# Draining the expert-value accumulators bank by bank, shared between the scalar and vector engines

A Trainium2 kernel in raw Bass, reviewed for correctness before it was run.

## The reference

~~~python
import math
import jax, jax.numpy as jnp
from jax import lax
import numpy as np
D_MODEL = 2048
BATCH = 1
SEQ = 256
DEPTH = 1
DN_HEADS = 8
DN_DK = 128
DN_DV = 128
CONV_W = 4
RET_HEADS = 8
RET_DK = 64
RET_DV = 128
CHUNK = 64
ROPE_BASE = 10000.0
N_KEYS = 128
N_EXPERTS = N_KEYS * N_KEYS
PK_HEADS = 8
PK_DQ = 256
PK_TOPK = 16
TOK_BLOCK = 128
PLE_DIM = 256
EPS = 1e-6
DN_QK = DN_HEADS * DN_DK
DN_V = DN_HEADS * DN_DV
CONV_CH = 2 * DN_QK + DN_V
RET_QK = RET_HEADS * RET_DK
RET_V = RET_HEADS * RET_DV
D_MIX = DN_V + RET_V
SPLIT_SIZES = (CONV_CH, DN_V, DN_HEADS, DN_HEADS, RET_QK, RET_QK, RET_V, RET_V)
IN_COLS = CONV_CH + DN_V + 2 * DN_HEADS + 2 * RET_QK + 2 * RET_V
kernel_name = "hybrid_deltanet_retention_peer_block"
def rms_norm(x, w):
    xf = x.astype(jnp.float32)
    y = xf * lax.rsqrt(jnp.mean(xf * xf, axis=-1, keepdims=True) + EPS)
    return (y * w.astype(jnp.float32)).astype(x.dtype)
def l2norm(x):
    return x * lax.rsqrt(jnp.sum(x * x, axis=-1, keepdims=True) + EPS)
def causal_conv_silu(x, w):
    s = x.shape[1]
    xp = jnp.pad(x, ((0, 0), (CONV_W - 1, 0), (0, 0)))
    y = sum(xp[:, j:j + s, :] * w[:, j] for j in range(CONV_W))
    return jax.nn.silu(y)
def rotary(x, positions):
    half = x.shape[-1] // 2
    inv_freq = ROPE_BASE ** (-jnp.arange(half, dtype=jnp.float32) / half)
    ang = positions.astype(jnp.float32)[..., None] * inv_freq
    cos = jnp.cos(ang)[:, :, None, :]
    sin = jnp.sin(ang)[:, :, None, :]
    x1, x2 = x[..., :half], x[..., half:]
    return jnp.concatenate([x1 * cos - x2 * sin, x1 * sin + x2 * cos], axis=-1)
def _chunks(t, n):
    b, _, h = t.shape[:3]
    t = t.reshape((b, n, CHUNK, h) + t.shape[3:])
    return jnp.moveaxis(t, 3, 1)
def _unchunk(t):
    b, h, n, c = t.shape[:4]
    return jnp.moveaxis(t, 1, 3).reshape((b, n * c, h) + t.shape[4:])
def gated_delta_rule(q, k, v, g, beta):
    b, s, h, dk = q.shape
    dv = v.shape[-1]
    n = s // CHUNK
    q, k, v, g, beta = (_chunks(t, n) for t in (q, k, v, g, beta))
    g = jnp.cumsum(g, axis=-1)
    causal = jnp.tril(jnp.ones((CHUNK, CHUNK), dtype=bool))
    strict = jnp.tril(jnp.ones((CHUNK, CHUNK), dtype=bool), -1)
    decay = jnp.exp(jnp.where(causal, g[..., :, None] - g[..., None, :], -jnp.inf))
    k_beta = k * beta[..., None]
    kk = jnp.einsum('bhncd,bhnmd->bhncm', k_beta, k) * decay
    a_mat = jnp.where(strict, kk, 0.0) + jnp.eye(CHUNK, dtype=q.dtype)
    rhs = jnp.concatenate([v * beta[..., None], k_beta * jnp.exp(g)[..., None]], axis=-1)
    sol = lax.linalg.triangular_solve(a_mat, rhs, left_side=True, lower=True, unit_diagonal=True)
    u, w = sol[..., :dv], sol[..., dv:]
    attn = jnp.einsum('bhncd,bhnmd->bhncm', q, k) * decay
    def step(state, xs):
        q_c, k_c, u_c, w_c, g_c, attn_c = xs
        v_new = u_c - jnp.einsum('bhck,bhkv->bhcv', w_c, state)
        o_c = (jnp.einsum('bhck,bhkv->bhcv', q_c * jnp.exp(g_c)[..., None], state)
               + jnp.einsum('bhcm,bhmv->bhcv', attn_c, v_new))
        g_end = g_c[..., -1:]
        state = (state * jnp.exp(g_end)[..., None]
                 + jnp.einsum('bhck,bhcv->bhkv', k_c * jnp.exp(g_end - g_c)[..., None], v_new))
        return state, o_c
    state0 = jnp.zeros((b, h, dk, dv), q.dtype)
    xs = tuple(jnp.moveaxis(t, 2, 0) for t in (q, k, u, w, g, attn))
    _, out = lax.scan(step, state0, xs)
    return _unchunk(jnp.moveaxis(out, 0, 2))
def retention_chunked(q, k, v):
    b, s, h, dk = q.shape
    dv = v.shape[-1]
    n = s // CHUNK
    q, k, v = (_chunks(t, n) for t in (q, k, v))
    log_gamma = jnp.log1p(-jnp.exp2(-5.0 - jnp.arange(RET_HEADS, dtype=jnp.float32)))
    pos = jnp.arange(CHUNK, dtype=jnp.float32)
    rel = pos[:, None] - pos[None, :]
    d_mat = jnp.exp(jnp.where(rel >= 0, rel * log_gamma[:, None, None], -jnp.inf))
    attn = jnp.einsum('bhncd,bhnmd->bhncm', q, k) * d_mat[None, :, None]
    inner = jnp.einsum('bhncm,bhnmv->bhncv', attn, v)
    xi = jnp.exp((pos + 1.0) * log_gamma[:, None])[None, :, :, None]
    zeta = jnp.exp((CHUNK - 1.0 - pos) * log_gamma[:, None])[None, :, :, None]
    chunk_decay = jnp.exp(CHUNK * log_gamma)[None, :, None, None]
    def step(state, xs):
        q_c, k_c, v_c = xs
        cross = jnp.einsum('bhck,bhkv->bhcv', q_c, state) * xi
        state = state * chunk_decay + jnp.einsum('bhck,bhcv->bhkv', k_c * zeta, v_c)
        return state, cross
    state0 = jnp.zeros((b, h, dk, dv), q.dtype)
    xs = tuple(jnp.moveaxis(t, 2, 0) for t in (q, k, v))
    _, cross = lax.scan(step, state0, xs)
    return _unchunk(inner + jnp.moveaxis(cross, 0, 2))
def peer(xn, w_pq, sub_keys, expert_u, expert_v):
    b, s, d = xn.shape
    t = b * s
    xt = xn.reshape(t, d)
    q = (xt @ w_pq).reshape(t, PK_HEADS, 2, PK_DQ // 2)
    scores = jnp.einsum('thpc,hpnc->thpn', q, sub_keys).astype(jnp.float32)
    s1, i1 = lax.top_k(scores[:, :, 0], PK_TOPK)
    s2, i2 = lax.top_k(scores[:, :, 1], PK_TOPK)
    cand_s = (s1[..., :, None] + s2[..., None, :]).reshape(t, PK_HEADS, PK_TOPK * PK_TOPK)
    cand_i = (i1[..., :, None] * N_KEYS + i2[..., None, :]).reshape(t, PK_HEADS, PK_TOPK * PK_TOPK)
    top_s, sel = lax.top_k(cand_s, PK_TOPK)
    idx = jnp.take_along_axis(cand_i, sel, axis=-1)
    gates = jax.nn.softmax(top_s, axis=-1)
    nb = t // TOK_BLOCK
    idx = idx.reshape(nb, TOK_BLOCK, PK_HEADS * PK_TOPK)
    gates = gates.reshape(nb, TOK_BLOCK, PK_HEADS * PK_TOPK)
    xb = xt.reshape(nb, TOK_BLOCK, d)
    def block(args):
        x_blk, i_blk, g_blk = args
        pre = jnp.einsum('tkd,td->tk', expert_u[i_blk], x_blk).astype(jnp.float32)
        act = jax.nn.gelu(pre, approximate=False) * g_blk
        return jnp.einsum('tk,tkd->td', act.astype(x_blk.dtype), expert_v[i_blk])
    out = lax.map(block, (xb, idx, gates))
    return out.reshape(b, s, d)
def setup_inputs(seed: int = 0) -> dict:
    key = jax.random.key(seed)
    ks = jax.random.split(key, 24)
    f32 = jnp.float32
    def nrm(k, shape, scale):
        return jax.random.normal(k, shape, f32) * scale
    def gain(k, shape):
        return 1.0 + 0.02 * jax.random.normal(k, shape, f32)
    L = DEPTH
    x = nrm(ks[0], (BATCH, SEQ, D_MODEL), 1.0)
    p = nrm(ks[1], (L, BATCH, SEQ, PLE_DIM), 1.0)
    positions = (jax.random.randint(ks[2], (BATCH, 1), 0, 1024, dtype=jnp.int32)
                 + jnp.arange(SEQ, dtype=jnp.int32)[None, :])
    norm_mix = gain(ks[3], (L, D_MODEL))
    w_in = nrm(ks[4], (L, D_MODEL, IN_COLS), D_MODEL ** -0.5)
    conv_w = nrm(ks[5], (L, CONV_CH, CONV_W), CONV_W ** -0.5)
    a_log = jnp.log(jax.random.uniform(ks[6], (L, DN_HEADS), f32, 1.0, 16.0))
    dt = jnp.exp(jax.random.uniform(ks[7], (L, DN_HEADS), f32, math.log(1e-3), math.log(1e-1)))
    dt_bias = dt + jnp.log(-jnp.expm1(-dt))
    dn_norm = gain(ks[8], (L, DN_DV))
    ret_gn_w = gain(ks[9], (L, RET_V))
    ret_gn_b = nrm(ks[10], (L, RET_V), 0.02)
    w_out = nrm(ks[11], (L, D_MIX, D_MODEL), D_MIX ** -0.5)
    norm_ffn = gain(ks[12], (L, D_MODEL))
    w_pq = nrm(ks[13], (L, D_MODEL, PK_HEADS * PK_DQ), D_MODEL ** -0.5)
    sub_keys = nrm(ks[14], (L, PK_HEADS, 2, N_KEYS, PK_DQ // 2), (PK_DQ // 2) ** -0.5)
    expert_u = nrm(ks[15], (L, N_EXPERTS, D_MODEL), D_MODEL ** -0.5)
    expert_v = nrm(ks[16], (L, N_EXPERTS, D_MODEL), PK_HEADS ** -0.5)
    norm_ple = gain(ks[17], (L, D_MODEL))
    w_ple_gate = nrm(ks[18], (L, D_MODEL, D_MODEL), D_MODEL ** -0.5)
    w_ple_proj = nrm(ks[19], (L, PLE_DIM, D_MODEL), PLE_DIM ** -0.5)
    norm_final = gain(ks[20], (D_MODEL,))
    return {"x": x, "p": p, "positions": positions, "norm_mix": norm_mix, "w_in": w_in,
            "conv_w": conv_w, "a_log": a_log, "dt_bias": dt_bias, "dn_norm": dn_norm,
            "ret_gn_w": ret_gn_w, "ret_gn_b": ret_gn_b, "w_out": w_out, "norm_ffn": norm_ffn,
            "w_pq": w_pq, "sub_keys": sub_keys, "expert_u": expert_u, "expert_v": expert_v,
            "norm_ple": norm_ple, "w_ple_gate": w_ple_gate, "w_ple_proj": w_ple_proj,
            "norm_final": norm_final}
def reference(x, p, positions, norm_mix, w_in, conv_w, a_log, dt_bias, dn_norm, ret_gn_w, ret_gn_b,
              w_out, norm_ffn, w_pq, sub_keys, expert_u, expert_v, norm_ple, w_ple_gate, w_ple_proj,
              norm_final):
    f32 = jnp.float32
    b, s, _ = x.shape
    splits = [int(c) for c in np.cumsum(SPLIT_SIZES)[:-1]]
    h = x
    for i in range(DEPTH):
        hn = rms_norm(h, norm_mix[i])
        proj = jnp.einsum('bsd,dc->bsc', hn, w_in[i]).astype(f32)
        conv_in, dn_z, dn_a, dn_b, r_q, r_k, r_v, r_g = jnp.split(proj, splits, axis=-1)
        qkv = causal_conv_silu(conv_in, conv_w[i].astype(f32))
        dq, dk, dv = jnp.split(qkv, [DN_QK, 2 * DN_QK], axis=-1)
        dq = l2norm(dq.reshape(b, s, DN_HEADS, DN_DK)) * (DN_DK ** -0.5)
        dk = l2norm(dk.reshape(b, s, DN_HEADS, DN_DK))
        dv = dv.reshape(b, s, DN_HEADS, DN_DV)
        beta = jax.nn.sigmoid(dn_b)
        g = -jnp.exp(a_log[i].astype(f32)) * jax.nn.softplus(dn_a + dt_bias[i].astype(f32))
        o_dn = gated_delta_rule(dq, dk, dv, g, beta)
        o_dn = rms_norm(o_dn, dn_norm[i]) * jax.nn.silu(dn_z.reshape(b, s, DN_HEADS, DN_DV))
        o_dn = o_dn.reshape(b, s, DN_V)
        rq = rotary(r_q.reshape(b, s, RET_HEADS, RET_DK), positions)
        rk = rotary(r_k.reshape(b, s, RET_HEADS, RET_DK), positions) * (RET_DK ** -0.5)
        rv = r_v.reshape(b, s, RET_HEADS, RET_DV)
        o_r = retention_chunked(rq, rk, rv)
        mu = jnp.mean(o_r, axis=-1, keepdims=True)
        var = jnp.mean(jnp.square(o_r - mu), axis=-1, keepdims=True)
        o_r = ((o_r - mu) * lax.rsqrt(var + EPS)).reshape(b, s, RET_V)
        o_r = (o_r * ret_gn_w[i].astype(f32) + ret_gn_b[i].astype(f32)) * jax.nn.silu(r_g)
        mixed = jnp.concatenate([o_dn, o_r], axis=-1).astype(h.dtype)
        h = h + jnp.einsum('bsc,cd->bsd', mixed, w_out[i])
        hn = rms_norm(h, norm_ffn[i])
        h = h + peer(hn, w_pq[i], sub_keys[i], expert_u[i], expert_v[i])
        gate = jax.nn.sigmoid((rms_norm(h, norm_ple[i]) @ w_ple_gate[i]).astype(f32))
        ple = (p[i] @ w_ple_proj[i]).astype(f32)
        h = h + (gate * ple).astype(h.dtype)
    return rms_norm(h, norm_final)
_drawn_inputs = setup_inputs
def setup_inputs(seed=0):
    import zlib
    import numpy as np
    out = dict(_drawn_inputs(seed))
    spreads = {}
    factors = {'dn_norm': 11.183,
     'ret_gn_w': 11.174,
     'ret_gn_b': 11.436,
     'norm_ffn': 7.489,
     'norm_ple': 64.0,
     'norm_final': 8.27}
    for name, (base, spread) in spreads.items():
        noise = np.random.default_rng([zlib.crc32(name.encode()), seed]).standard_normal(out[name].shape)
        drawn = base * np.exp(spread * noise) if base else spread * noise
        out[name] = __import__('jax').numpy.asarray(drawn.astype(out[name].dtype))
    for name, factor in factors.items():
        out[name] = (out[name] * factor).astype(out[name].dtype)
    return out
~~~

## The kernel before

This version passed the check below.

Parts that the change does not touch are left out, as marked.

~~~python
from contextlib import ExitStack
import numpy as np
import concourse.bass as bass
from concourse import mybir
F32 = mybir.dt.float32
F32R = mybir.dt.float32r
BF16 = mybir.dt.bfloat16
I32 = mybir.dt.int32
U32 = mybir.dt.uint32
ALU = mybir.AluOpType
ACT = mybir.ActivationFunctionType
AX_X = mybir.AxisListType.X
ds = bass.ds
P = 128
SEQ = 256
TB = SEQ // P
D = 2048
DC = D // P
DN_HEADS, DK = 8, 128
RET_HEADS, RET_DK, RET_DV = 8, 64, 128
HALF = RET_DK // 2
CONV_CH = 3 * DN_HEADS * DK
CONV_W = 4
N_KEYS = 128
PK_HEADS = 8
TOPK = 16
PLE = 256
ALL_CONSTS = 16 * 7
EPS = 1e-6
MASKED = -1e30
LOWEST = -3.0e38
UNIT_TILES = 12
WEIGH_UNITS = 2
WEIGHINGS = TB * PK_HEADS // WEIGH_UNITS
GATE_TILES = 4
WEIGH_TILES = WEIGH_UNITS * UNIT_TILES + GATE_TILES
WEIGH_ROUNDS = WEIGH_TILES // 4
LAST_WEIGH = WEIGH_TILES * (WEIGHINGS - 1) + GATE_TILES
SPREAD = 512
G_CHUNKS = 4
G_BLOCKS = N_KEYS // G_CHUNKS
TWO_PI = 6.283185307179586
TWO_PI_PARTS = (6.28125, 0.001934051513671875, 1.2556659146142806e-06)
PI_BELOW = 3.1415925
ROUNDER = 12582912.0
HEAD_ORDER = (0, 2, 1, 3)
LEVELS = 7
SECOND_ORDER = ((0, 4, 4), (4, 8, -4), (8, G_BLOCKS, 0))
SQUARE_LEVELS = 4
U_BANK = 6
TILE = 1024
RAW = 4
SPLIT = 2
CONV_CHUNKS = CONV_CH // P
RQK_CHUNKS = 2 * RET_HEADS * RET_DK // P
IN_CHUNKS = CONV_CHUNKS + RQK_CHUNKS
ROW_GROUPS = 6
T_ROW = 2 * IN_CHUNKS
FEW = 32
MANY = SEQ - FEW
FEW_GROUPS = P // FEW
FEW_STEPS = PK_HEADS * TOPK // FEW_GROUPS
FEW_FROM = P - FEW
AHEAD = 2
FEW_SLOTS = 4
AB_ROUND = IN_CHUNKS // 2 - 2
T_OUT = T_ROW + 8 * ROW_GROUPS
T_PQ = T_OUT + 8 * D // 512
PQ_CHUNKS = PK_HEADS * 2
T_U = T_PQ + 2 * PQ_CHUNKS
CHUNKS = N_KEYS
T_V = T_U + 2 * CHUNKS
T_PLE = T_V + 2 * CHUNKS
T_GATE = T_PLE + 4
T_END = T_GATE + 8 * D // 512
TAKEN_OUT = IN_CHUNKS + ROW_GROUPS + D // 512 - 1
TAKEN_H0 = TAKEN_OUT + PQ_CHUNKS + TB
TAKEN_H = TAKEN_H0 + TB
TAKEN_PLE = TAKEN_H + 4
C_IDENT, C_IOTA, C_INVF = 0, 128, 256
C_TOKEN = 257
C_KEEP = 259
C_LEVEL = 0
C_NEGA = C_LEVEL + LEVELS * P
C_NEGD = C_NEGA + P
C_RETD = C_NEGD + P
C_MIX = C_RETD + RET_HEADS * 3 * P
# ... lines 88 to 110 left out
def build(nc, x, w_in_cols, w_in_rows, w_ab, w_out, w_pq, expert_u, expert_v, u_table, v_table, w_gate, w_ple, p_t,
          positions, norm_ffn, keep_c, mix_c, norm_cols, conv_cols, sub_keys_t, ab_cols, dn_norm, ret_gn_w,
          ret_gn_b, norm_final, out, h_spill, gate_map, few_picks, few_scales):
    with ExitStack() as ctx:
        def sb(name, shape, dt=F32):
            return ctx.enter_context(nc.sbuf_tensor(name, shape, dt))
        def sem(name):
            return ctx.enter_context(nc.semaphore(name))
# ... lines 119 to 138 left out
        ps = ctx.enter_context(nc.psum_tensor("ps", [P, 8, 512], F32))
# ... lines 140 to 185 left out
        def hold(eng, name, s, value):
            eng.wait_ge(s, value)
            eng.sem_inc(held[name], 1)
        def load_tile(sp, n, slot, src, first=False):
            if not first:
                sp.wait_ge(lo_ready, n - RAW + 1)
            sp.dma_start(raw[:, slot, :], src).then_inc(weights_landed[slot], 16)
        def round_tile(act, n, slot, use, turn, first=False):
            act.wait_ge(weights_landed[slot], 16 * turn + 16)
            if not first:
                act.wait_ge(hi_used, n - SPLIT + 1)
                act.wait_ge(lo_ready, n - SPLIT + 1)
            act.activation(hi[:, use, :], raw[:, slot, :], ACT.Copy).then_inc(hi_ready, 1)
        def rest_tile(dve, n, slot, use, first=False):
            dve.wait_ge(hi_ready, n + 1)
            if not first:
                dve.wait_ge(lo_used, n - SPLIT + 1)
            dve.tensor_tensor(lo[:, use, :], raw[:, slot, :], hi[:, use, :].bitcast(F32),
                              ALU.subtract).then_inc(lo_ready, 1)
        def tile_at(base, i, per, k):
            assert base % RAW == 0 and per % RAW == 0
            return (base + k + per * i, (base + k) % RAW, (base + k) % SPLIT,
                    (base + k) // RAW + (per // RAW) * i)
        def pair_tile(pe, n, use, k, out_ap, turn=None, tokens=SEQ):
            def first_tokens(x):
                return x if tokens == SEQ else x.rearrange("p (h t) -> p h t", h=2)[:, :, 0:tokens]
            pe.wait_ge(hi_ready, n + 1)
            for d8 in range(8):
                d = 8 * k + d8
                if turn is not None:
                    wait_turned(pe, turn, d, 1)
                mm = pe.matmul(first_tokens(out_ap), hi[:, use, d8 * P:(d8 + 1) * P], first_tokens(act_pair[:, d, :]),
                               start=(d == 0), stop=False)
            mm.then_inc(hi_used, 1)
            pe.wait_ge(lo_ready, n + 1)
            for d8 in range(8):
                mm = pe.matmul(out_ap[:, 0:tokens], lo[:, use, d8 * P:(d8 + 1) * P], act_hi[:, 8 * k + d8, 0:tokens],
                               start=False, stop=(k == 1 and d8 == 7))
            mm.then_inc(lo_used, 1)
        def both_halves(bank):
            return ps[:, bank, :].rearrange("p (h t) -> p t h", h=2)
        def row_tile(pe, n, use, k, outs, last=7, turn=None, first_d=0):
            pe.wait_ge(hi_ready, n + 1)
            for tb in range(TB):
                for k2 in range(2):
# ... lines 231 to 234 left out
                    mm = pe.matmul(outs[tb], act_lo[:, first_d + d, t], w, start=False, stop=False)
            mm.then_inc(hi_used, 1)
            pe.wait_ge(lo_ready, n + 1)
            for tb in range(TB):
                for k2 in range(2):
                    mm = pe.matmul(outs[tb], act_hi[:, first_d + 2 * k + k2, tb * P:tb * P + P],
                                   lo[:, use, k2 * 512:(k2 + 1) * 512], start=False,
                                   stop=(k == last and k2 == 1))
            mm.then_inc(lo_used, 1)
        squares_summed, mean_ready, root_ready = sem("squares_summed"), sem("mean_ready"), sem("root_ready")
        diag_ready, turned, act_hi_ready, act_lo_ready = (sem("diag_ready"), sem("turned"), sem("act_hi_ready"),
# ... lines 246 to 304 left out
        def wait_turned(pe, turn, d, banks):
            pe.wait_ge(act_lo_ready, DC * turn + (max(d + 1, 8) if turn == 3 else max(d + 1, 2 * banks)))
        squares_out = region(8192, TB, D)
        taken, ab_copied, selector_ready = sem("taken"), sem("ab_copied"), sem("selector_ready")
# ... lines 309 to 381 left out
        few_part = keep[:, C_IOTA:C_IOTA + 2 * FEW_STEPS]
        x_few, few_rows = region(CHUNKS * MANY, D), region(CHUNKS * SEQ - D, D)
        few_sum = x_few
        few_slots = [few_rows[:, 0:TILE], few_rows[:, TILE:D], region(4608, TILE), region(4608 + TILE, TILE)]
        v_cols = [small[:, 0:8 * MANY].rearrange("p (b t) -> p b t", b=8), region(CHUNKS * MANY - 2048, 8, MANY)]
        selector_few = region(16384, P)
        ids_f = region(23600 + 64, 2, PK_HEADS, TOPK)
# ... lines 389 to 392 left out
        final = region(24576, TB, D)
        keys_landed, scores_done, scores_ready = sem("keys_landed"), sem("scores_done"), sem("scores_ready")
        expert_bank, gates_in, gates_exp, gates_ready = (sem("expert_bank"), sem("gates_in"), sem("gates_exp"),
                                                         sem("gates_ready"))
        pre_ready, zeros_ready, map_cleared, gates_placed = sem("pre_ready"), sem("zeros_ready"), sem("map_cleared"), [sem(f"gates_placed{b}") for b in range(TB)]
        map_landed, gated = [sem(f"map_landed{b}") for b in range(2)], sem("gated")
        stage_hi_ready, stage_lo_ready = sem("stage_hi_ready"), sem("stage_lo_ready")
        h_back, p_landed, final_landed = sem("h_back"), sem("p_landed"), sem("final_landed")
        sigmoid_ready, out_ready, out_stored = (sem("sigmoid_ready"), [sem(f"out_ready{b}") for b in range(TB)],
                                                sem("out_stored"))
        p_hi_ready, p_lo_ready, weighted, scale_ready = (sem("p_hi_ready"), sem("p_lo_ready"), sem("weighted"),
                                                         sem("scale_ready"))
        gate_scale_ready = sem("gate_scale_ready")
        few_scaled, ids_ready, few_written, few_read = (sem("few_scaled"), sem("ids_ready"), sem("few_written"),
                                                        sem("few_read"))
        few_rows_in, x_few_ready, few_landed = sem("few_rows_in"), sem("x_few_ready"), [sem(f"few_landed{b}") for b in range(FEW_SLOTS)]
        scales_written = sem("scales_written")
        few_done, few_pre, few_gelu = sem("few_done"), sem("few_pre"), sem("few_gelu")
        v_taken, rows_done, selector_few_ready = sem("v_taken"), sem("rows_done"), sem("selector_few_ready")
        psg = ps[:].rearrange("p b (j n) -> p b j n", j=4)
        ps2 = ps[:].rearrange("p (b c) n -> p b (c n)", c=2)
        spread = ps[:, 4:8, :].rearrange("p b (c t) -> p (b c) t", c=2)
        qkv2 = region(8192, 8, 512)
        neg_a = mixc[:, C_NEGA:C_NEGA + P].unsqueeze(1)
        neg_d = mixc[:, C_NEGD:C_NEGD + P].unsqueeze(1)
        level_mask = mixc[:, 0:LEVELS * P].rearrange("p (l n) -> p l n", l=LEVELS)
        ret_decay = mixc[:, C_RETD:].rearrange("p (h n) -> p h n", h=RET_HEADS)
        one_c, eps_c = one[:, 0:1], one[:, 1:2]
        trig_k, trig_p = region(6144, SEQ), region(6400, SEQ)
        def channel(what, g, j):
            b = g // 2
            return qkv[:, 8 * what + 4 * (g % 2) + j, b * P:(b + 1) * P]
        def half_of(x, level, odd):
            return x.rearrange("p (b o w) -> p b o w", o=2, w=1 << level)[:, :, odd]
        def halves_of(x, level, odd):
            return x.rearrange("p j (b o w) -> p j b o w", o=2, w=1 << level)[:, :, :, odd]
        def change(g):
# ... lines 430 to 434 left out
        def rotate(eng, at, x):
# ... lines 436 to 438 left out
            eng.drain()
            eng.tensor_tensor(t1, x1, sin_b if x else cos_b, ALU.mult)
            eng.tensor_tensor(t2, x2, cos_b if x else sin_b, ALU.mult)
            eng.drain()
# ... lines 443 to 445 left out
        def take_ple(dve, g):
            dve.wait_ge(lo_used, T_PLE + g + 1)
            dve.tensor_copy(ple[:, :, 512 * g:512 * (g + 1)],
                            ps[:, 2 - 2 * (g % 2):4 - 2 * (g % 2), :]).then_inc(taken, 1)
# ... lines 450 to 455 left out
        def _(sp):
# ... lines 457 to 471 left out
            sp.dma_start(gate_map.rearrange("(p a f) o -> p a (f o)", p=P, f=SPREAD),
                         zeros.unsqueeze(1).broadcast_to([P, CHUNKS * MANY // SPREAD, SPREAD])).then_inc(map_cleared, 16)
            stream(T_OUT, w_out, 0, (T_PQ - T_OUT) // RAW)
            stream(T_PQ, w_pq, 0, (T_U - T_PQ) // RAW)
# ... lines 476 to 506 left out
        def _(act):
# ... lines 508 to 543 left out
            act.wait_ge(consts_landed, ALL_CONSTS)
            act.activation(ab_part(0), ab_w[:, 0:8], ACT.Copy).then_inc(ab_hi_ready, 1)
            with act.Fori(CONV_CHUNKS // 2 + 1, AB_ROUND + 1) as i:
                chunk_round(0, i, lambda i, c: None)
            act.wait_ge(ab_used, 1)
            act.activation(ab_part(0), ab_w[:, 8:16], ACT.Copy).then_inc(ab_hi_ready, 1)
            with act.Fori(AB_ROUND + 1, IN_CHUNKS // 2) as i:
                chunk_round(0, i, lambda i, c: None)
# ... lines 552 to 591 left out
            def k_to_rows(b):
                for g in range(2):
                    act.wait_ge(kv_turned, 4 * b + 2 * g + 1)
                    act.activation(k_row[:, 2 * b + g], psg[:, 2 * g], ACT.Copy).then_inc(k_rows, 1)
            k_to_rows(0)
            for tb in range(TB):
                act.wait_ge(ret_out, tb + 1)
                act.activation(mixed[:, tb, 1024:2048], ps2[:, 2 + tb], ACT.Copy).then_inc(ret_copied, 1)
            k_to_rows(1)
            def square_ret(tb):
# ... lines 602 to 604 left out
            def copy_inner(level):
                for g in range(4):
                    act.wait_ge(inner_done, 4 * level + g - 3)
                    act.activation(inner[:, g], psg[:, g], ACT.Copy).then_inc(inner_copied, 1)
            copy_inner(1)
            act.wait_ge(kv_turned, 8)
# ... lines 611 to 624 left out
            act.wait_ge(new_done, 2)
            act.activation(v_new[:, 1], psg[:, 1], ACT.Copy).then_inc(values_copied, 1)
            for g in range(2):
                act.wait_ge(state_done, g + 1)
                act.activation(state[:, g], psg[:, 4 + g], ACT.Copy).then_inc(state_copied, 1)
            def square_first(g):
                act.wait_ge(o_done, g + 1)
                act.activation(o_sq[:, g], psg[:, 6 + g], ACT.Square).then_inc(o_squared, 1)
            def copy_values(g):
                act.wait_ge(new_done, g + 3)
                act.activation(v_new[:, 2 + g], psg[:, 4 + g], ACT.Copy).then_inc(values_copied, 1)
            def scale_state(g):
                act.wait_ge(q_state, g + 1)
# ... lines 638 to 665 left out
            def group_rounds(base, after, start=2):
                for n in range(4 * 8):
                    if n >= start:
                        round_tile(act, *tile_at(base + n // 4 * 4, 0, 4, n % 4))
                    for k, step in after.items():
                        if n % 8 == k and n > 8:
                            step(n // 8 - 1)
            def square_group(g, before):
                act.wait_ge(taken, before + g + 1)
                for tb in range(TB):
                    square(act, xh, tb, g, 4)
# ... lines 677 to 694 left out
            def copy_scores(q):
                for tb in range(TB):
                    act.wait_ge(scores_done, TB * q + tb + 1)
                    act.activation(scores_quad[:, q, :, tb], ps[:, score_bank(q, tb), :].rearrange("p (j n) -> p j n", j=2),
                                   ACT.Copy).then_inc(scores_ready, 1)
            for i in range(1, PQ_CHUNKS // 2):
                for k in range(4):
# ... lines 702 to 706 left out
            def gelu_chunk(c, parity):
                hold(act, "act", pre_ready, c + 1)
                act.activation(experts[:, ds(c, 1), :], pre[:, parity:parity + 1, :], ACT.Gelu).then_inc(expert_bank, 1)
            def expert_round(i, first=False):
                for c in range(2):
                    for k in range(2):
# ... lines 713 to 727 left out
            FEW_ROUND = LAST_WEIGH // 4 + 2
# ... lines 729 to 736 left out
            for g in range(FEW_GROUPS):
                at = slice(g * FEW, (g + 1) * FEW)
                expert_round(FEW_ROUND + g)
                act.dma_start(x_few[at], h_spill[MANY:SEQ, :]).then_inc(few_rows_in, 16)
                act.dma_start(few_stat[at], few_scales).then_inc(few_read, 16)
            expert_round(FEW_ROUND + 4)
            act.dma_start(few_rows, norm_ffn.partition_broadcast(P)).then_inc(few_rows_in, 16)
            expert_round(FEW_ROUND + 5)
            act.wait_ge(few_written, 16 * 2)
            for g in range(FEW_GROUPS):
                at = slice(g * FEW, (g + 1) * FEW)
                picks = slice(g * FEW_STEPS, (g + 1) * FEW_STEPS)
                act.dma_start(few_pick[at], few_picks.rearrange("s q h r -> s q (h r)")[:, :, picks]).then_inc(few_read, 16)
                if g % 2 == 1:
                    expert_round(FEW_ROUND + 6 + g // 2)
            with act.Fori(FEW_ROUND + 8, CHUNKS // 2) as i:
                expert_round(i)
            def stage_chunk(v, r, c, first=False):
                if not first:
                    hold(act, "act", lo_used, T_V + v - 3)
                act.activation(stages[c][:, 0:MANY].unsqueeze(1), experts[:, ds(4 * r + c, 1), :],
                               ACT.Copy).then_inc(stage_hi_ready, 1)
            def value_round(half, i, here, following, first=False):
                for c in range(4):
                    v = CHUNKS * half + 4 * i + c
                    round_tile(act, T_V + v, c % RAW, c % SPLIT, T_V // RAW + CHUNKS // RAW * half + i)
                    if first and c < 2:
                        gelu_chunk(CHUNKS - 2 + c, c)
                    if c < 4 - AHEAD:
                        stage_chunk(v + AHEAD, here, c + AHEAD)
                    elif following is not None:
                        if half == 0 and c == 4 - AHEAD and i is not G_BLOCKS - 1:
                            hold(act, "act", gated, i + 2)
                        stage_chunk(v + AHEAD, following, c + AHEAD - 4)
            act.wait_ge(gated, 1)
            for c in range(AHEAD):
                stage_chunk(c, 0, c, first=True)
            value_round(0, 0, 0, 1, first=True)
            with act.Fori(1, G_BLOCKS - 1) as i:
                value_round(0, i, i, i + 1)
            value_round(0, G_BLOCKS - 1, G_BLOCKS - 1, SECOND_ORDER[0][2])
            with act.Fori(0, 3) as i:
                value_round(1, i, i + 4, i + 5)
            value_round(1, 3, 7, 0)
            act.wait_ge(few_pre, 1)
            act.activation(few_act[:], few_act[:], ACT.Gelu).then_inc(few_gelu, 1)
            with act.Fori(4, 7) as i:
                value_round(1, i, i - 4, i - 3)
            value_round(1, 7, 3, 8)
            with act.Fori(8, CHUNKS // 8) as i:
                value_round(1, i, i, i + 1)
            act.wait_ge(stage_lo_ready, CHUNKS + CHUNKS // 2)
            act.dma_start(xh, h_spill.rearrange("(b p) d -> p b d", p=P)).then_inc(h_back, 16)
            act.dma_start(p_rows, p_t).then_inc(p_landed, 16)
            with act.Fori(CHUNKS // 8, G_BLOCKS - 1) as i:
                value_round(1, i, i, i + 1)
            act.wait_ge(p_landed, 16)
            act.activation(act_hi[:, 8:10, :], p_rows, ACT.Copy).then_inc(p_hi_ready, 1)
            value_round(1, G_BLOCKS - 1, G_BLOCKS - 1, None)
            warm_root(act)
            act.wait_ge(stage_lo_ready, 2 * CHUNKS)
            act.dma_start(final_w, norm_final.partition_broadcast(P)).then_inc(final_landed, 16)
            for k in range(2):
                round_tile(act, *tile_at(T_PLE, 0, 4, k))
            for tb in range(TB):
                act.wait_ge(taken, TAKEN_H0 - TB + tb + 1)
                square(act, xh, tb, 0, 2)
            round_tile(act, *tile_at(T_PLE, 0, 4, 2))
            for tb in range(TB):
                act.wait_ge(taken, TAKEN_H - TB + tb + 1)
                square(act, xh, tb, 1, 2)
            act_turn(act, 3, 2, half=0)
            round_tile(act, *tile_at(T_PLE, 0, 4, 3))
            act_root(act, 1)
            round_tile(act, *tile_at(T_GATE, 0, 4, 0))
            act_turn(act, 3, 2, half=1)
            round_tile(act, *tile_at(T_GATE, 0, 4, 1))
            act.wait_ge(gate_scale_ready, 1)
            def sigmoid_group(g, parity):
                act.wait_ge(lo_used, T_GATE + 8 * g + 8)
                act.wait_ge(taken, TAKEN_PLE + g - 1)
                for tb in range(TB):
# ... lines 819 to 821 left out
            group_rounds(T_GATE, start=2, after={1: lambda g: sigmoid_group(g, g % 2), 6: lambda g: square_group(g, TAKEN_PLE)})
            act.wait_ge(lo_used, T_END)
            act.wait_ge(taken, TAKEN_PLE + 2)
            for tb in range(TB):
# ... lines 826 to 833 left out
            act.wait_ge(scale_ready, 1)
            act.activation(final[:, 0, 0:1536], final[:, 0, 0:1536], ACT.Copy, scale=stat[:, 14:15]).then_inc(out_ready[0], 1)
        @block.vector
        def _(dve):
# ... lines 838 to 852 left out
            def convolve(c, parity):
                if not (isinstance(c, int) and c < 2):
                    dve.wait_ge(silu_done, c - 1)
                y, src = conv_y[:, parity, :], conv_in[:, parity, :]
                dve.wait_ge(lo_used, 2 * c + 2)
                dve.tensor_reduce(src, both_halves(parity), AX_X, ALU.add).then_inc(taken, 1)
                dve.drain()
                dve.tensor_scalar(y, src, conv_w[:, ds(4 * c + 3, 1)], None, ALU.mult)
# ... lines 861 to 865 left out
            def take_rqk(c, parity):
                dve.wait_ge(lo_used, 2 * c + 2)
                dve.tensor_reduce(rqk[:, ds(c - CONV_CHUNKS, 1), :], both_halves(parity).unsqueeze(1), AX_X,
                                  ALU.add).then_inc(taken, 1)
# ... lines 870 to 889 left out
            def take_rows(g, parity):
                dve.wait_ge(lo_used, T_ROW + 8 * g + 8)
                dve.tensor_scalar(rows[:, ds(g, 1)].rearrange("p a b c -> p (a b) c"),
                                  ps[:, 2 - 2 * parity:4 - 2 * parity, :], 1.0, None, ALU.mult).then_inc(taken, 1)
            def group_round(base, i, take, first=False, skip=0, between={}):
                for g in range(2):
                    for k in range(8):
# ... lines 897 to 1038 left out
            def ret_finish(tb, step):
# ... lines 1040 to 1054 left out
                dve.drain()
            def update_inverse(level, last=False, between={}):
                for g in range(4):
                    dve.wait_ge(outer_done, 4 * level + g - 3)
# ... lines 1059 to 1126 left out
            def take_out(g, parity):
                dve.wait_ge(lo_used, T_OUT + 8 * g + 8)
                dve.tensor_tensor(xh[:, :, ds(512 * g, 512)], ps[:, 2 - 2 * parity:4 - 2 * parity, :],
                                  xn[:, :, ds(512 * g, 512)], ALU.add).then_inc(taken, 1)
# ... lines 1131 to 1138 left out
            rest_tile(dve, *tile_at(T_PQ, 0, 4, 0)[:3])
            dve.wait_ge(lo_used, T_PQ)
            for tb in range(TB):
                dve.tensor_tensor(xh[:, tb, 1536:D], ps[:, tb, :], xn[:, tb, 1536:D], ALU.add).then_inc(last_added, 1)
# ... lines 1143 to 1152 left out
            def take_query(c, parity):
                dve.wait_ge(lo_used, T_PQ + 2 * c + 2)
                dve.tensor_reduce(query_t[:, ds(c, 1), :], both_halves(parity).unsqueeze(1), AX_X, ALU.add).then_inc(taken, 1)
            chunk_round(T_PQ, 0, lambda i, c: c and take_query(0, 0), skip=2)
            with dve.Fori(1, PQ_CHUNKS // 4) as i:
                chunk_round(T_PQ, i, lambda i, c: take_query(2 * i + c - 1, 1 - c))
            def take_pre(c, parity):
                dve.wait_ge(lo_used, T_U + 2 * c + 2)
                dve.wait_ge(expert_bank, c + 1)
                dve.tensor_reduce(pre[:, parity, :], both_halves(U_BANK + parity)[:, 0:MANY, :], AX_X,
# ... lines 1163 to 1280 left out
            FEW_CHUNK = CHUNKS - 8
# ... lines 1282 to 1309 left out
            def few_sums():
                dve.drain()
                dve.tensor_reduce(few_act[:], few_part.rearrange("p (r q) -> p r q", q=2), AX_X,
                                  ALU.add).then_inc(few_pre, 1)
            def few_weigh():
# ... lines 1315 to 1319 left out
            def few_work(half, i, c):
                at = 16 * half * 8 + 4 * i + c
                if at in FEW_AT:
                    FEW_AT[at]()
            FEW_AT = {}
            FEW_U_FROM, FEW_U_TO, FEW_V_FROM, FEW_V_TO = 2, 140, 147, 253
            for k, (n, q) in enumerate(halves_u):
                FEW_AT[FEW_U_FROM + k * (FEW_U_TO - FEW_U_FROM) // len(halves_u)] = lambda n=n, q=q: few_half(n, q)
            FEW_AT[FEW_U_TO] = few_sums
            FEW_AT[FEW_V_FROM - 1] = few_weigh
            for k, (n, q) in enumerate(halves_v):
                FEW_AT[FEW_V_FROM + k * (FEW_V_TO - FEW_V_FROM) // len(halves_v)] = lambda n=n, q=q: few_half(n, q)
            def stage_rest(v):
                p, c = v % CHUNKS // 4, v % 4
                r = p if v < CHUNKS else p + next(moved for start, stop, moved in SECOND_ORDER if start <= p < stop)
                dve.wait_ge(stage_hi_ready, v + 1)
                dve.tensor_tensor(stages[c][:, MANY:2 * MANY].unsqueeze(1), experts[:, ds(4 * r + c, 1), :],
                                  stages[c][:, 0:MANY].unsqueeze(1).bitcast(F32), ALU.subtract).then_inc(stage_lo_ready, 1)
            def value_tile(half, i, c):
                v = CHUNKS * half + 4 * i + c
                rest_tile(dve, T_V + v, c % RAW, c % SPLIT)
                if v + AHEAD < 2 * CHUNKS:
                    stage_rest(v + AHEAD)
            def take_half(half):
                dve.wait_ge(lo_used, T_V + CHUNKS * (half + 1))
                for b in range(8):
                    dve.tensor_reduce(v_cols[half][:, b], ps[:, b, 0:2 * MANY].rearrange("p (h t) -> p t h", h=2), AX_X,
                                      ALU.add).then_inc(v_taken, 1)
            apply_gates(0)
            for v in range(AHEAD):
                stage_rest(v)
            for j in range(G_BLOCKS):
                for c in range(4):
                    if c == 1 and j + 1 < G_BLOCKS:
                        if j == G_BLOCKS - 2:
                            dve.wait_ge(expert_bank, CHUNKS + 2)
                        apply_gates(j + 1)
                    value_tile(0, j, c)
                    if j == 0 and c == 0:
                        take_pre(CHUNKS - 1, 1)
                    few_work(0, j, c)
            for i in range(CHUNKS // 4):
                for c in range(4):
                    value_tile(1, i, c)
                    if i == 0 and c == 0:
                        take_half(0)
                    few_work(1, i, c)
            def add_experts(half):
                for tb in range(TB):
                    dve.wait_ge(rows_done, TB * half + tb + 1)
                    dst = xh[:, tb, half * 1024:(half + 1) * 1024].rearrange("p (b n) -> p b n", b=2)
                    dve.tensor_tensor(dst, ps[:, 4 * half + 2 * tb:4 * half + 2 * tb + 2, :], dst,
                                      ALU.add).then_inc(taken, 1)
            dve.memset(selector_few[:, 0:FEW_FROM], 0.0)
            dve.tensor_reduce(selector_few[:, FEW_FROM:P], ident.rearrange("p (g s) -> p s g", g=FEW_GROUPS), AX_X,
                              ALU.add).then_inc(selector_few_ready, 1)
            dve.wait_ge(p_hi_ready, 1)
            dve.tensor_tensor(act_lo[:, 8:10, :], p_rows, act_hi[:, 8:10, :].bitcast(F32),
                              ALU.subtract).then_inc(p_lo_ready, 1)
            rest_tile(dve, *tile_at(T_PLE, 0, 4, 0)[:3])
            take_half(1)
            dve.wait_ge(h_back, 16)
            add_experts(0)
            rest_tile(dve, *tile_at(T_PLE, 0, 4, 1)[:3])
# ... lines 1384 to 1389 left out
            dve_scale(dve, 1, 2, TB + 8 + 4)
            dve.sem_inc(gate_scale_ready, 1)
            take_ple(dve, 2)
            take_ple(dve, 3)
# ... lines 1394 to 1425 left out
        def _(pool):
# ... lines 1427 to 1471 left out
            for n in range(2 * FEW_STEPS):
                r, table = n % FEW_STEPS, u_table if n < FEW_STEPS else v_table
                for q in range(2):
# ... lines 1475 to 1478 left out
                    elif m >= 2:
                        pool.wait_ge(stage_lo_ready, CHUNKS + 14)
                    elif n >= 1:
                        pool.wait_ge(few_done, 2 * n + q - 1)
# ... lines 1483 to 1492 left out
        def _(pe):
# ... lines 1494 to 1705 left out
                                       keys_t[:, hp, :], start=True, stop=True)
                    mm.then_inc(scores_done, 1)
            pe.wait_ge(keys_landed, 16)
            for i in range(1, PQ_CHUNKS // 2):
                for c in range(2):
                    pe.wait_ge(taken, TAKEN_OUT - 1 + 2 * i + c)
                    pair_chunk(T_PQ, i, c)
                    if c == 0 and i >= 2 and i % 2 == 0:
                        score_keys(i // 2 - 1)
            def expert_round(i):
                for c in range(2):
                    if not (isinstance(i, int) and i == 0):
                        pe.wait_ge(pre_ready, 2 * i + c - 1)
                    pair_chunk(T_U, i, c, bank=U_BANK, tokens=MANY,
                               between=(lambda: score_keys(3)) if isinstance(i, int) and c == 0 else None)
            expert_round(0)
            with pe.Fori(1, CHUNKS // 2) as i:
                expert_round(i)
            def value_round(half, i, first=False):
                for c in range(4):
                    v, use = CHUNKS * half + 4 * i + c, c % SPLIT
                    pe.wait_ge(hi_ready, T_V + v + 1)
                    pe.wait_ge(stage_lo_ready, v + 1)
                    for b in range(8):
                        if first and c == 0 and half == 1:
                            pe.wait_ge(v_taken, b + 1)
                        if first and c == 0 and half == 0 and b >= U_BANK:
                            pe.wait_ge(pre_ready, CHUNKS - 1 + b - U_BANK)
                        mm = pe.matmul(ps[:, b, 0:2 * MANY], hi[:, use, b * P:(b + 1) * P], stages[c],
                                       start=(first and c == 0), stop=False, skip_group_check=True)
                    mm.then_inc(hi_used, 1)
                    pe.wait_ge(lo_ready, T_V + v + 1)
                    for b in range(8):
                        mm = pe.matmul(ps[:, b, 0:MANY], lo[:, use, b * P:(b + 1) * P], stages[c][:, 0:MANY],
                                       start=False, stop=False, skip_group_check=True)
                    mm.then_inc(lo_used, 1)
            def expert_rows(half):
                if half == 1:
                    pe.wait_ge(v_taken, 16)
                for tb in range(TB):
                    if tb == 1:
                        pe.wait_ge(selector_few_ready, 1)
                        pe.wait_ge(few_done, 4 * FEW_STEPS)
                        for q in range(2):
                            if half == 0:
                                pe.wait_ge(v_taken, 8 + 2 + q + 1)
                            c = slice(TILE * half + 512 * q, TILE * half + 512 * (q + 1))
                            pe.matmul(ps[:, 4 * half + 2 + q, :], selector_few, few_sum[:, c], start=True, stop=False,
                                      skip_group_check=True)
                    n = P if tb == 0 else FEW_FROM
                    for b in range(8):
                        if half == 0 and b % 4 == 0:
                            pe.wait_ge(v_taken, 8 + 2 * tb + b // 4 + 1)
                        mm = pe.matmul(ps[0:n, 4 * half + 2 * tb + b // 4, (b % 4) * P:(b % 4 + 1) * P],
                                       v_cols[half][:, b, tb * P:tb * P + n], ident, start=(tb == 0), stop=True,
                                       skip_group_check=True)
                    mm.then_inc(rows_done, 1)
            def ple_tile(g):
                n, _, use, _ = tile_at(T_PLE, 0, 4, g)
                pe.wait_ge(taken, TAKEN_H0 if g < 2 else TAKEN_H + g - 1)
                row_tile(pe, n, use, 0, [ps[:, 2 - 2 * (g % 2) + tb, :] for tb in range(TB)], last=0, first_d=8)
            for half in range(2):
                value_round(half, 0, first=True)
                with pe.Fori(1, CHUNKS // 4) as i:
                    value_round(half, i)
            pe.wait_ge(p_lo_ready, 1)
            for half in range(2):
                expert_rows(half)
            for g in range(2):
                ple_tile(g)
            pe.wait_ge(taken, TAKEN_H)
            pe_turn_half(pe, xh, 0)
            for g in range(2, 4):
                ple_tile(g)
            pe.wait_ge(taken, TAKEN_PLE)
            pe_turn_half(pe, xh, 1)
            row_groups(T_GATE, D // 512, TAKEN_PLE, turn=3, bank=4)
_OUTS = [((1, SEQ, D), "float32")]
def kernel(**inputs):
    import numpy as _np
    import concourse.bacc as _bacc
    from concourse import mybir as _mybir
    from concourse.bass_utils import run_bass_kernel_spmd as _run
    a = {k: _np.asarray(v) for k, v in inputs.items()}
# ... lines 1790 to 1835 left out
    args = [nc.dram_tensor(k, v.shape, _mybir.dt.from_np(v.dtype), kind="ExternalInput").ap()
            for k, v in arrays.items()]
    args.append(nc.dram_tensor("out_0", (SEQ, D), F32, kind="ExternalOutput").ap())
    args.append(nc.dram_tensor("h_spill", (SEQ, D), F32, kind="Internal").ap())
    args.append(nc.dram_tensor("gate_map", (P * CHUNKS * MANY, 1), F32, kind="Internal").ap())
    args.append(nc.dram_tensor("few_picks", (FEW, 3, PK_HEADS, TOPK), U32, kind="Internal").ap())
    args.append(nc.dram_tensor("few_scales", (FEW, 1), F32, kind="Internal").ap())
# ... lines 1843 to 1846 left out
~~~

## The change

At the end of each half of the expert-value product, the eight PSUM banks used to wait for the whole last chunk, and then the vector engine folded the two 224-column halves with a reduction. The new version finishes the last chunk one bank at a time and signals each bank with `bank_done`. The scalar engine copies the first half of that bank into `v_cols`, and the vector engine adds the second half in place. The drain is thereby pipelined over three engines, and the tensor engine can start the next half sooner.

~~~diff
--- before.py
+++ after.py
@@ -407,8 +407,9 @@
                                                         sem("few_read"))
         few_rows_in, x_few_ready, few_landed = sem("few_rows_in"), sem("x_few_ready"), [sem(f"few_landed{b}") for b in range(FEW_SLOTS)]
         scales_written = sem("scales_written")
         few_done, few_pre, few_gelu = sem("few_done"), sem("few_pre"), sem("few_gelu")
+        bank_done, bank_copied = sem("bank_done"), sem("bank_copied")
         v_taken, rows_done, selector_few_ready = sem("v_taken"), sem("rows_done"), sem("selector_few_ready")
         psg = ps[:].rearrange("p b (j n) -> p b j n", j=4)
         ps2 = ps[:].rearrange("p (b c) n -> p b (c n)", c=2)
         spread = ps[:, 4:8, :].rearrange("p b (c t) -> p (b c) t", c=2)
@@ -755,11 +756,17 @@
                 if not first:
                     hold(act, "act", lo_used, T_V + v - 3)
                 act.activation(stages[c][:, 0:MANY].unsqueeze(1), experts[:, ds(4 * r + c, 1), :],
                                ACT.Copy).then_inc(stage_hi_ready, 1)
-            def value_round(half, i, here, following, first=False):
+            def copy_half(half):
+                for b in range(8):
+                    act.wait_ge(bank_done, 8 * half + b + 1)
+                    act.activation(v_cols[half][:, b], ps[:, b, 0:MANY], ACT.Copy).then_inc(bank_copied, 1)
+            def value_round(half, i, here, following, first=False, before=()):
                 for c in range(4):
                     v = CHUNKS * half + 4 * i + c
+                    if c in before:
+                        before[c]()
                     round_tile(act, T_V + v, c % RAW, c % SPLIT, T_V // RAW + CHUNKS // RAW * half + i)
                     if first and c < 2:
                         gelu_chunk(CHUNKS - 2 + c, c)
                     if c < 4 - AHEAD:
@@ -774,9 +781,10 @@
             value_round(0, 0, 0, 1, first=True)
             with act.Fori(1, G_BLOCKS - 1) as i:
                 value_round(0, i, i, i + 1)
             value_round(0, G_BLOCKS - 1, G_BLOCKS - 1, SECOND_ORDER[0][2])
-            with act.Fori(0, 3) as i:
+            value_round(1, 0, 4, 5, before={1: lambda: copy_half(0)})
+            with act.Fori(1, 3) as i:
                 value_round(1, i, i + 4, i + 5)
             value_round(1, 3, 7, 0)
             act.wait_ge(few_pre, 1)
             act.activation(few_act[:], few_act[:], ACT.Gelu).then_inc(few_gelu, 1)
@@ -792,8 +800,9 @@
                 value_round(1, i, i, i + 1)
             act.wait_ge(p_landed, 16)
             act.activation(act_hi[:, 8:10, :], p_rows, ACT.Copy).then_inc(p_hi_ready, 1)
             value_round(1, G_BLOCKS - 1, G_BLOCKS - 1, None)
+            copy_half(1)
             warm_root(act)
             act.wait_ge(stage_lo_ready, 2 * CHUNKS)
             act.dma_start(final_w, norm_final.partition_broadcast(P)).then_inc(final_landed, 16)
             for k in range(2):
@@ -1334,17 +1343,19 @@
                 r = p if v < CHUNKS else p + next(moved for start, stop, moved in SECOND_ORDER if start <= p < stop)
                 dve.wait_ge(stage_hi_ready, v + 1)
                 dve.tensor_tensor(stages[c][:, MANY:2 * MANY].unsqueeze(1), experts[:, ds(4 * r + c, 1), :],
                                   stages[c][:, 0:MANY].unsqueeze(1).bitcast(F32), ALU.subtract).then_inc(stage_lo_ready, 1)
-            def value_tile(half, i, c):
+            def value_tile(half, i, c, between=None):
                 v = CHUNKS * half + 4 * i + c
                 rest_tile(dve, T_V + v, c % RAW, c % SPLIT)
+                if between is not None:
+                    between()
                 if v + AHEAD < 2 * CHUNKS:
                     stage_rest(v + AHEAD)
             def take_half(half):
-                dve.wait_ge(lo_used, T_V + CHUNKS * (half + 1))
                 for b in range(8):
-                    dve.tensor_reduce(v_cols[half][:, b], ps[:, b, 0:2 * MANY].rearrange("p (h t) -> p t h", h=2), AX_X,
+                    dve.wait_ge(bank_copied, 8 * half + b + 1)
+                    dve.tensor_tensor(v_cols[half][:, b], ps[:, b, MANY:2 * MANY], v_cols[half][:, b],
                                       ALU.add).then_inc(v_taken, 1)
             apply_gates(0)
             for v in range(AHEAD):
                 stage_rest(v)
@@ -1359,11 +1370,9 @@
                         take_pre(CHUNKS - 1, 1)
                     few_work(0, j, c)
             for i in range(CHUNKS // 4):
                 for c in range(4):
-                    value_tile(1, i, c)
-                    if i == 0 and c == 0:
-                        take_half(0)
+                    value_tile(1, i, c, between=(lambda: take_half(0)) if i == 0 and c == 0 else None)
                     few_work(1, i, c)
             def add_experts(half):
                 for tb in range(TB):
                     dve.wait_ge(rows_done, TB * half + tb + 1)
@@ -1720,10 +1729,23 @@
                                between=(lambda: score_keys(3)) if isinstance(i, int) and c == 0 else None)
             expert_round(0)
             with pe.Fori(1, CHUNKS // 2) as i:
                 expert_round(i)
-            def value_round(half, i, first=False):
-                for c in range(4):
+            def last_chunk(half):
+                v, c, use = CHUNKS * (half + 1) - 1, 3, 3 % SPLIT
+                pe.wait_ge(hi_ready, T_V + v + 1)
+                pe.wait_ge(stage_lo_ready, v + 1)
+                pe.wait_ge(lo_ready, T_V + v + 1)
+                for b in range(8):
+                    mm = pe.matmul(ps[:, b, 0:2 * MANY], hi[:, use, b * P:(b + 1) * P], stages[c],
+                                   start=False, stop=False, skip_group_check=True)
+                    if b == 7:
+                        mm.then_inc(hi_used, 1)
+                    pe.matmul(ps[:, b, 0:MANY], lo[:, use, b * P:(b + 1) * P], stages[c][:, 0:MANY],
+                              start=False, stop=False, skip_group_check=True).then_inc(bank_done, 1)
+                pe.sem_inc(lo_used, 1)
+            def value_round(half, i, first=False, chunks=4):
+                for c in range(chunks):
                     v, use = CHUNKS * half + 4 * i + c, c % SPLIT
                     pe.wait_ge(hi_ready, T_V + v + 1)
                     pe.wait_ge(stage_lo_ready, v + 1)
                     for b in range(8):
@@ -1765,10 +1787,12 @@
                 pe.wait_ge(taken, TAKEN_H0 if g < 2 else TAKEN_H + g - 1)
                 row_tile(pe, n, use, 0, [ps[:, 2 - 2 * (g % 2) + tb, :] for tb in range(TB)], last=0, first_d=8)
             for half in range(2):
                 value_round(half, 0, first=True)
-                with pe.Fori(1, CHUNKS // 4) as i:
+                with pe.Fori(1, CHUNKS // 4 - 1) as i:
                     value_round(half, i)
+                value_round(half, CHUNKS // 4 - 1, chunks=3)
+                last_chunk(half)
             pe.wait_ge(p_lo_ready, 1)
             for half in range(2):
                 expert_rows(half)
             for g in range(2):
~~~

## The check

The check is the build for the chip, then a run in the instruction-level simulator with its race detector on. The run must end, and the outputs must be finite and agree with the reference within bounds. The ways it can end:

A. it passes
B. a data race: two accesses to the same memory (SBUF, PSUM or DRAM) that nothing orders, a PSUM bank conflict among them
C. a semaphore race: a wait that different increments can meet, or an increment or clear that is not ordered with a wait and can change what the wait sees
D. deadlock or hang: instructions wait on each other for ever, whether the build finds the cycle, the simulator stops, or the run times out
E. NaN or inf turns up in an output or on the way
F. wrong values: finite, but they differ from the reference by more than the check allows
G. a read of memory that was never written or still holds another tile's data, or an access out of bounds
H. the build refuses the kernel: no space, an operand or instruction that the hardware rules do not allow, or a check of the builder such as low-precision accumulation
I. the chip stops the program with an error

## The review, before the run

**Increment of `lo_used` in `last_chunk` (least trust).** The last `lo` matmul of each bank now carries `bank_done`, so the count is kept by a bare `pe.sem_inc(lo_used, 1)` with no drain. The Trainium skill's PSUM page says an increment by a sequencer-only instruction may fire when earlier matmuls are only dispatched. Its consumers must therefore be traced.
- Target T_V+128: `rest_tile` for tile 129 overwrites `lo[:, 1]`, and `stage_chunk(131)` overwrites `stages[3]`. The ACT steps `round_tile` 129 and `stage_chunk(131)` come after `copy_half(0)`, which waits for `bank_done` 8. DVE's `rest_tile` 129 needs `hi_ready` from that round. Both are ordered without `lo_used`.
- Target T_V+127: `rest_tile` 128 rewrites `lo[:, 0]` and `stage_chunk(130)` rewrites `stages[2]`, both last read by chunk 126. Both stand before `copy_half(0)` and rely on `lo_used` alone. If the bare increment could overtake chunk 126's completion, this wait could be met by the wrong increment. `lo_ready` T_V+128 proves only that chunk 125 has finished.
- Half 1: tile T_PLE waits for `hi_ready` from a round after `copy_half(1)`, so it is closed.

With PE increments taken in stream order, the 127th is chunk 126's and all is sound. No line of code closes this case independently.

**PSUM banks.** PE finishes bank b (`hi`, then `lo`) and signals. ACT reads bank b after `bank_done >= 8*half+b+1`. DVE reads it after `bank_copied >= 8*half+b+1`. PE restarts it in half 1 after `pe.wait_ge(v_taken, b + 1)`. The three engines are always on different banks. `expert_rows` still waits on `v_taken` 9 to 12 for banks 0–3 and 16 for banks 4–7. DVE's add has one PSUM operand.

**Counts.** see below `hi_used` and `lo_used` still gain one per chunk: one round outside the loop, `Fori(1, 31)`, three chunks of round 31, then `last_chunk`, which makes 128. On ACT, round 0 of half 1 is peeled and `Fori(1, 3)` follows, so no round is lost or repeated.

**Deadlock, half 0 to 1.**
- ACT runs `round_tile` 128 (needs `hi_used` T_V+127), `stage_chunk(130)`, then `copy_half(0)`.
- DVE runs `rest_tile` 128, `take_half(0)`, `stage_rest(130)`.
- PE's `last_chunk(0)` needs only tile 127 and stage 127, both issued earlier.
- PE's chunk 128 then needs `stage_rest(128)`, done in the previous round.

There is no cycle.

**Deadlock, end of half 1.** `copy_half(1)` depends on PE, which needs `rest_tile` 255. DVE then waits for T_PLE's `hi_ready`, which ACT produces after the copies. Besides its landed weights and the wait for `stage_lo_ready` 256 before it, it needs only `hi_used` and `lo_ready`, so there is no cycle.

**Aliasing.** `v_cols[1]` is region 26624..28416. Assuming `experts` starts at region 0, it lies over chunks 118–126. ACT now writes it, but `last_chunk(1)` waits for `stage_lo_ready` 256, so all reads of those chunks are over. `v_cols[0]` lies in `small`. DVE's `apply_gates(31)` precedes `rest_tile` 127, which PE waits for before any `bank_done`. The few-token work runs past position 128, so its scratch could not lie there before either.

**Removed wait.** `take_half` no longer waits on `lo_used`. The chain PE, ACT, DVE through `bank_copied` covers the same matmuls.

**Shapes and numerics.** Both operands are [128, 224]. A copy followed by an add gives the same sum as the two-element reduction. The `hi` and `lo` matmuls keep `start=False` on a bank already opened, and reading with `stop=False` is as before.

**Build.** Two more semaphores and a `sem_inc` on PE are needed; `sem_inc` is already used on other engines.

Chances: A 52%, B 11%, C 25%, D 5%, E 1%, F 2%, G 1%, H 2%, I 1%.

Forecast: A.

## The result

The version failed with a semaphore race.

~~~text
SemaphoreRace: Activation (I-2672) waits for semaphore $107 lo_used >= 559, which can be met by PE (I-12821) (incremented it to 559) and also by PE (I-12841) (incremented it to 560): on hardware the wait may pass after either.
~~~

## The repair

A later version passed the same check. Against the failing version:

~~~diff
--- before.py
+++ after.py
@@ -753,19 +753,22 @@
             with act.Fori(FEW_ROUND + 8, CHUNKS // 2) as i:
                 expert_round(i)
             def stage_chunk(v, r, c, first=False):
                 if not first:
                     hold(act, "act", lo_used, T_V + v - 3)
                 act.activation(stages[c][:, 0:MANY].unsqueeze(1), experts[:, ds(4 * r + c, 1), :],
                                ACT.Copy).then_inc(stage_hi_ready, 1)
             def copy_half(half):
                 for b in range(8):
-                    act.wait_ge(bank_done, 8 * half + b + 1)
+                    if b < 7:
+                        act.wait_ge(bank_done, 7 * half + b + 1)
+                    else:
+                        act.wait_ge(lo_used, T_V + CHUNKS * (half + 1))
                     act.activation(v_cols[half][:, b], ps[:, b, 0:MANY], ACT.Copy).then_inc(bank_copied, 1)
             def value_round(half, i, here, following, first=False, before=()):
                 for c in range(4):
                     v = CHUNKS * half + 4 * i + c
                     if c in before:
                         before[c]()
                     round_tile(act, T_V + v, c % RAW, c % SPLIT, T_V // RAW + CHUNKS // RAW * half + i)
                     if first and c < 2:
                         gelu_chunk(CHUNKS - 2 + c, c)
@@ -1735,20 +1738,19 @@
                 pe.wait_ge(hi_ready, T_V + v + 1)
                 pe.wait_ge(stage_lo_ready, v + 1)
                 pe.wait_ge(lo_ready, T_V + v + 1)
                 for b in range(8):
                     mm = pe.matmul(ps[:, b, 0:2 * MANY], hi[:, use, b * P:(b + 1) * P], stages[c],
                                    start=False, stop=False, skip_group_check=True)
                     if b == 7:
                         mm.then_inc(hi_used, 1)
                     pe.matmul(ps[:, b, 0:MANY], lo[:, use, b * P:(b + 1) * P], stages[c][:, 0:MANY],
-                              start=False, stop=False, skip_group_check=True).then_inc(bank_done, 1)
-                pe.sem_inc(lo_used, 1)
+                              start=False, stop=False, skip_group_check=True).then_inc(bank_done if b < 7 else lo_used, 1)
             def value_round(half, i, first=False, chunks=4):
                 for c in range(chunks):
                     v, use = CHUNKS * half + 4 * i + c, c % SPLIT
                     pe.wait_ge(hi_ready, T_V + v + 1)
                     pe.wait_ge(stage_lo_ready, v + 1)
                     for b in range(8):
                         if first and c == 0 and half == 1:
                             pe.wait_ge(v_taken, b + 1)
                         if first and c == 0 and half == 0 and b >= U_BANK:
~~~

## Which parts matter

Each of these was run through the same check:

- only the part of the repair at lines 762 to 762 (from `act.wait_ge(bank_done, 8 * half + b + 1)`) of the failing version: failed with a semaphore race, as before
- only the part of the repair at lines 1744 to 1745 (from `start=False, stop=False, skip_group_check=True).then_inc(bank_done, 1)`) of the failing version: deadlocked ("DeadlockException: Deadlock detected! / simulate(): machine quiescent with 26 timeline(s) still parked — deadlock: /   core 0 I-12858: parked on DeviceAcquire { device: Engine { engine: PE, component: WAIT_STAGE }, role: OTHER, parts: DeviceParts { mask: 65535, mode: 0 } }")

## Why

**The lines.** In `last_chunk` the last `lo` matmul of each bank carries `bank_done`, so the chunk's step of `lo_used` moved to a bare `pe.sem_inc(lo_used, 1)`. Before the change that step was on a matmul, `mm.then_inc(lo_used, 1)`.

**The numbers.** `T_V` works out to 64 + 48 + 32 + 32 + 256 = 432. The 559 in the message is therefore `T_V + 127`, and 560 is `T_V + 128`.

The 559 increment belongs to the last `lo` matmul of chunk 126, and the 560 one to the bare increment for chunk 127. The instruction numbers agree. After I-12821 come three waits (12822 to 12824) and sixteen matmuls (12825 to 12840), so the `sem_inc` is I-12841.

On the scalar engine, `hold(act, "act", lo_used, T_V + v - 3)` equals 559 for v = 130. That is `stage_chunk(130)` in `value_round(1, 0, 4, 5, ...)` at c = 0, before `copy_half(0)`.

**The order that breaks.** The bare increment is guarded by `hi_ready`, `stage_lo_ready` and `lo_ready` at chunk 127's values. The strongest of these, `lo_ready` 560, comes from `rest_tile` of tile `T_V + 127`, which waited for `lo_used` 558. That proves chunk 125 complete, not chunk 126.

Matmuls are queued, and a sequencer-only increment does not wait for them to complete. The bare increment can therefore take `lo_used` from 558 to 559 while chunk 126 is still running. The wait for 559 then passes on the wrong increment.

`round_tile` for tile `T_V + 128` has already waited for `hi_used` 559, so chunk 126's `hi` matmuls are done. Its `lo` matmuls still read `stages[2][:, 0:MANY]`, which `stage_chunk(130)` overwrites. They also read `lo[:, 0]`, which `rest_tile` for tile `T_V + 128` overwrites after the same wait for 559 on the vector engine. The message names only the scalar engine's wait.

**The repair.** `.then_inc(bank_done if b < 7 else lo_used, 1)`, with the `sem_inc` removed, puts the step back on the chunk's last `lo` matmul. It now fires on completion, and matmuls complete in program order, so 560 cannot come before 559. This is a cure, not a silencing of the check.

The line in `copy_half` does not remove the race: alone it failed with the semaphore race, as before. It is needed because bank 7 no longer increments `bank_done`, which now rises by 7 per half. The waits become `7 * half + b + 1`, and bank 7 is signalled by `lo_used >= T_V + CHUNKS * (half + 1)`.

The matmul lines alone deadlocked. In code order, the scalar engine reaches `copy_half(0)`, b = 7, and waits for `bank_done` 8, but `last_chunk(0)` gives only 7. The eighth stands in `last_chunk(1)`, after chunk 128 on PE. Chunk 128 waits at b = 7 for `v_taken` 8. That comes from `take_half(0)`, which waits for `bank_copied` 8 from the scalar engine's stuck step.

The parked I-12858 fits. With the `sem_inc` gone, chunk 128's two leading waits are 12841 and 12842, and then each bank has a wait and a matmul. Bank 7's wait is 12857 and its matmul is 12858.

**Not settled.** The runs do not show whether the vector engine's wait for 559 would be reported too, or whether half 1's bare increment would be. Nor do they show whether one matmul could carry both increments, or a drain before the `sem_inc` would pass (not run).

## On a chip

It could do harm on a chip. The Trainium skill's PSUM page says semaphore operations run on the sequencer and may fire while earlier matmuls are still in flight, so chunk 126's `lo` matmuls could read `stages[2]` or `lo[:, 0]` after they were overwritten and give wrong sums with no error. No chip run is shown, so how often the window opens is not known.

## The review in hindsight

The review named the cause and the exact pair, then chose another letter. It listed `stage_chunk(130)` and the wait for `T_V+127`, and observed that `lo_ready` `T_V+128` proves only chunk 125 finished. It also cited the rule that a sequencer-only increment may fire early.

The step that went wrong is "With PE increments taken in stream order, the 127th is chunk 126's and all is sound." That assumes the very thing the cited rule denies, and no line supports it. The next sentence, "No line of code closes this case independently", should have decided the forecast as C. Giving C 25% and A 52% left an open suspicion standing as a pass.

A small overstatement is that these writes "rely on `lo_used` alone". For `stage_chunk(130)`, the preceding `round_tile` also waits for `hi_used` 559, which covers chunk 126's `hi` matmuls. Its `lo` matmuls remain exposed, so the conclusion is unchanged.

Before any run, the code had shown enough: the old increments of `lo_used` in this stage were all on matmuls, the new one was not, and a wait for the value one below it stood before any `bank_done` wait.

## What to carry to other kernels

When a completion increment moves from an engine instruction to a bare `sem_inc`, check every wait for a value that earlier instructions may not yet have supplied, the value just below it among them, as well as the value itself. The bare increment may arrive first and meet the earlier wait in place of the real producer. Check that each step of the counter fires on completion and in the order that its waits assume, and if a matmul's increment is reassigned to another semaphore, recount every wait on both semaphores, because here changing only the producer side deadlocked.
